# A change to a kernel

A Trainium2 kernel in raw Bass for eight cores. Each change is traced through the code before it is run; then its result is given, and at the end why.

## The inputs

From the reference program:

~~~python
D_MODEL = 1024
BATCH = 4
SEQ = 4096
DEPTH = 1
CHUNK = 64
D_MIX = D_MODEL
D_CONV = D_MIX // 2
CONV_HEADS = 8
CONV_WIDTH = 3
D_POOL = D_MIX - D_CONV
POOL_WINDOWS = (2, 4, 8, 16)
POOL_GROUPS = len(POOL_WINDOWS)
POOL_GC = D_POOL // POOL_GROUPS
D_FF = 2816
EPS = 1e-6
kernel_name = "hybrid_conv_pool_macaron_block"
def setup_inputs(seed: int = 0) -> dict:
    key = jax.random.key(seed)
    ks = jax.random.split(key, 20)
    f32 = jnp.float32
    def nrm(k, shape, fan_in):
        return jax.random.normal(k, shape, f32) * (fan_in ** -0.5)
    def gain(k, shape):
        return 1.0 + 0.02 * jax.random.normal(k, shape, f32)
    L = DEPTH
    return {
        "x": jax.random.normal(ks[0], (BATCH, SEQ, D_MODEL), f32),
        "norm_ffn1": gain(ks[1], (L, D_MODEL)),
        "ffn1_w_gate": nrm(ks[2], (L, D_MODEL, D_FF), D_MODEL),
        "ffn1_w_up": nrm(ks[3], (L, D_MODEL, D_FF), D_MODEL),
        "ffn1_w_down": nrm(ks[4], (L, D_FF, D_MODEL), D_FF),
        "norm_mix": gain(ks[5], (L, D_MODEL)),
        "w_in": nrm(ks[6], (L, D_MODEL, 3 * D_CONV + D_POOL), D_MODEL),
        "conv_w": nrm(ks[7], (L, CONV_WIDTH, D_CONV), CONV_WIDTH),
        "pool_w": nrm(ks[8], (L, POOL_GROUPS, POOL_GC, POOL_GC), POOL_GC),
        "pool_scale": gain(ks[9], (L, D_POOL)),
        "w_out": nrm(ks[10], (L, D_MIX, D_MODEL), D_MIX),
        "norm_ffn2": gain(ks[11], (L, D_MODEL)),
        "ffn2_w_gate": nrm(ks[12], (L, D_MODEL, D_FF), D_MODEL),
        "ffn2_w_up": nrm(ks[13], (L, D_MODEL, D_FF), D_MODEL),
        "ffn2_w_down": nrm(ks[14], (L, D_FF, D_MODEL), D_FF),
        "norm_final": gain(ks[15], (D_MODEL,)),
    }
~~~

## The kernel

This version passes the check below.

~~~python
import numpy as np
import concourse.bass as bass
import concourse.mybir as mybir
from contextlib import ExitStack
from concourse.bass_utils import run_bass_kernel_spmd
F32 = mybir.dt.float32
BF16 = mybir.dt.bfloat16
AF = mybir.ActivationFunctionType
ALU = mybir.AluOpType
D = 1024
DC = 8
DFF = 2816
FC = 22
HALO = 16
NCORE = 8
SEQ = 4096
EPS = 1e-6
WINDOWS = (2, 4, 8, 16)
WMAX = 512
TOK = (SEQ + HALO) // 2
WIDTHS = (512, 512, 512, 264, 256)
GROUPS = ((0, 1), (2, 3, 4))
XW = (520, 512, 512)
XHOME = ((0, 0), (1, 0), (2, 0), (0, 0), (0, 264))
XPIECES = (("l", "r"), ("a",), ("a",), ("l",), ("r",))
HPIECES = (("a",), ("l", "r"), ("a",), ("l",), ("r",))
WO_ORDER = (0, 1, 2, 4, 5, 6, 3, 7)
NSLOT = 6
SLOT = 4096
NROT = 6
NSQ = 6
NSILU = 3
G_FFN1, G_MIX, G_FFN2, G_FINAL = 0, 1, 2, 3
def _slab_table():
    tab = {}
    off = 0
    def put(name, n):
        nonlocal off
        tab[name] = (off, n)
        off += n
    for k in (1, 2):
        for s in range(11):
            put(("gu", k, s), 8 * 2 * 256)
        for d in range(8):
            put(("dn", k, d), FC * 128)
    put(("win", "u"), 8 * 512)
    for j in range(4):
        put(("win", j), 8 * 384)
    for s in range(2):
        put(("wo", s), 8 * 512)
    return tab, off
SLABS, WCOLS = _slab_table()
def _build_wstream(inp):
    w = np.empty((128, WCOLS), np.float32)
    def kview(m):
        K, N = m.shape
        return m.reshape(K // 128, 128, N).transpose(1, 0, 2)
    for k in (1, 2):
        wg = kview(np.asarray(inp[f"ffn{k}_w_gate"][0]))
        wu = kview(np.asarray(inp[f"ffn{k}_w_up"][0]))
        wd = kview(np.asarray(inp[f"ffn{k}_w_down"][0]))
        for s in range(11):
            off, n = SLABS[("gu", k, s)]
            blk = np.stack([wg[:, :, 256 * s:256 * (s + 1)], wu[:, :, 256 * s:256 * (s + 1)]], axis=2)
            w[:, off:off + n] = blk.reshape(128, n)
        for d in range(8):
            off, n = SLABS[("dn", k, d)]
            w[:, off:off + n] = wd[:, :, 128 * d:128 * (d + 1)].reshape(128, n)
    win = kview(np.asarray(inp["w_in"][0]))
    off, n = SLABS[("win", "u")]
    w[:, off:off + n] = win[:, :, 1536:2048].reshape(128, n)
    for j in range(4):
        off, n = SLABS[("win", j)]
        blk = np.stack([win[:, :, 0 + 128 * j:128 * (j + 1)],
                        win[:, :, 1024 + 128 * j:1024 + 128 * (j + 1)],
                        win[:, :, 512 + 128 * j:512 + 128 * (j + 1)]],
                       axis=2)
        w[:, off:off + n] = blk.reshape(128, n)
    wo = kview(np.asarray(inp["w_out"][0]))
    for s in range(2):
        off, n = SLABS[("wo", s)]
        w[:, off:off + n] = wo[:, :, 512 * s:512 * (s + 1)].reshape(128, n)
    return w
ENGS = ("pe", "act", "dve", "pool", "sp")
def ns_pe(w):
    return max(1.7 + w / 2.4, 100.0)
def ns_dve(w):
    return 160.0 + w / 0.96
def ns_stt(w):
    return 215.0 + w / 0.96
def ns_act(w):
    return 200.0 + w / 1.2
ISSUE = 600.0
DMA_LAT = 2000.0
DMA_RATE = 290.0
HOP = 120.0
PE_TAIL = 200.0
class Op:
    __slots__ = ("eng", "emit", "deps", "pos", "signal", "sigidx", "dma_key", "dma_cnt", "name", "waits",
                 "cost", "nbytes", "seq", "prio", "floating", "start", "done", "table")
    def __init__(self, eng, emit, name):
        self.eng = eng
        self.emit = emit
        self.deps = {}
        self.signal = False
        self.sigidx = 0
        self.dma_key = None
        self.dma_cnt = 0
        self.name = name
        self.waits = []
        self.done = None
        self.floating = False
        self.table = None
class Sched:
    def __init__(self):
        self.all = []
        self.ops = {e: [] for e in ENGS}
        self.last_writer = {}
        self.readers = {}
        self.dma_counts = {}
        self.pe_clock = 0.0
    def add(self, eng, emit, reads=(), writes=(), dma_key=None, name="", extra_deps=(), cost=0.0, nbytes=0,
            late=0.0, floating=False, table=None):
        op = Op(eng, emit, name)
        for dep in extra_deps:
            op.deps[dep] = "raw"
        for r in reads:
            w = self.last_writer.get(r)
            if w is not None:
                op.deps[w] = "raw"
        for r in writes:
            w = self.last_writer.get(r)
            if w is not None and w not in op.deps:
                op.deps[w] = "waw"
            for rd in self.readers.get(r, ()):
                if rd not in op.deps:
                    op.deps[rd] = "war"
        op.deps.pop(op, None)
        for r in reads:
            self.readers.setdefault(r, []).append(op)
        for r in writes:
            self.last_writer[r] = op
            self.readers[r] = []
        if dma_key is not None:
            op.dma_key = dma_key
            self.dma_counts[dma_key] = self.dma_counts.get(dma_key, 0) + 1
            op.dma_cnt = self.dma_counts[dma_key]
        op.cost, op.nbytes, op.floating, op.table = cost, nbytes, floating, table
        op.seq = len(self.all)
        op.prio = self.pe_clock + late
        if eng == "pe" and not floating:
            self.pe_clock += cost
        self.all.append(op)
        return op
    def order(self):
        users = {op: [] for op in self.all}
        missing = {}
        for op in self.all:
            missing[op] = len(op.deps)
            for d in op.deps:
                users[d].append(op)
        fixed = {e: [op for op in self.all if op.eng == e and not op.floating] for e in ("pe", "pool", "sp")}
        head = {e: 0 for e in fixed}
        free = {e: 0.0 for e in ENGS}
        ready = {}
        cand = {"act": [], "dve": [], "pe": []}
        table = None
        dma_free = 0.0
        def offer(op):
            t = 0.0
            for d, kind in op.deps.items():
                lat = 0.0 if d.eng == op.eng and d.dma_key is None else HOP
                if d.eng == "pe" and op.eng != "pe":
                    lat += PE_TAIL
                t = max(t, d.done + lat)
            ready[op] = t
            if op.eng in ("act", "dve") or op.floating:
                cand[op.eng].append(op)
        for op in self.all:
            if missing[op] == 0:
                offer(op)
        left = len(self.all)
        while left:
            best = None
            for e in ENGS:
                pick = None
                if e in fixed and head[e] < len(fixed[e]):
                    op = fixed[e][head[e]]
                    if missing[op] == 0:
                        pick = (max(free[e], ready[op]), op.prio, op.seq, op)
                for op in cand.get(e, ()):
                    key = (max(free[e], ready[op]), op.prio, op.seq, op)
                    if op.floating:
                        key = (key[0], -1.0, op.seq, op)
                    if pick is None or key[:3] < pick[:3]:
                        pick = key
                if pick is not None and (best is None or pick[0] < best[0]):
                    best = pick
            assert best is not None, [fixed[e][head[e]].name for e in fixed if head[e] < len(fixed[e])]
            start, op = best[0], best[3]
            e = op.eng
            op.start = start
            if op.dma_key is not None:
                free[e] = start + ISSUE
                dma_free = max(dma_free, start + ISSUE) + op.nbytes / DMA_RATE
                op.done = dma_free + DMA_LAT
            else:
                cost = op.cost
                if op.table is not None and op.table != table:
                    table = op.table
                    cost += 1300.0
                op.done = free[e] = start + cost
            if e in fixed and not op.floating:
                head[e] += 1
            else:
                cand[e].remove(op)
            op.pos = len(self.ops[e])
            self.ops[e].append(op)
            left -= 1
            for u in users[op]:
                missing[u] -= 1
                if missing[u] == 0:
                    offer(u)
    def plan(self):
        for eng in ENGS:
            maxpos = {}
            maxdma = {}
            for op in self.ops[eng]:
                for dep, kind in sorted(op.deps.items(), key=lambda kv: -kv[0].pos):
                    if dep.dma_key is not None:
                        if maxdma.get(dep.dma_key, 0) >= dep.dma_cnt:
                            continue
                        maxdma[dep.dma_key] = dep.dma_cnt
                        op.waits.append(dep)
                        continue
                    if dep.eng == eng:
                        if eng == "pe" or kind != "raw":
                            continue
                    if maxpos.get(dep.eng, -1) >= dep.pos:
                        continue
                    maxpos[dep.eng] = dep.pos
                    dep.signal = True
                    op.waits.append(dep)
        for eng in ENGS:
            n = 0
            for op in self.ops[eng]:
                if op.signal:
                    n += 1
                    op.sigidx = n
class TileD:
    def __init__(self, i):
        self.i = i
        self.name = "ABCDE"[i]
        self.W = WIDTHS[i]
        self.tok0 = sum(WIDTHS[:i])
        self.group = [k for k, g in enumerate(GROUPS) if i in g][0]
        self.col = sum(WIDTHS[j] for j in GROUPS[self.group] if j < i)
        self.xslot, self.xcol = XHOME[i]
        self.xpieces = XPIECES[i]
        self.pieces = HPIECES[i]
        self.is_first = i == 0
def build_program():
    nc = bass.Bass("TRN2", target_bir_lowering=False)
    xT = nc.dram_tensor("xT", [128, DC * TOK], F32, kind="ExternalInput").ap()
    wst = nc.dram_tensor("wst", [128, WCOLS], F32, kind="ExternalInput").ap()
    gains_d = nc.dram_tensor("gains", [128, 4, DC], F32, kind="ExternalInput").ap()
    convw_d = nc.dram_tensor("convw", [128, 4, 3], F32, kind="ExternalInput").ap()
    pscale_d = nc.dram_tensor("pscale", [128, 4], F32, kind="ExternalInput").ap()
    invc_d = nc.dram_tensor("invc", [128, 4, HALO], F32, kind="ExternalInput").ap()
    poolw_d = nc.dram_tensor("poolw", [128, 4, 128], F32, kind="ExternalInput").ap()
    outT = nc.dram_tensor("outT", [128, DC * TOK], F32, kind="ExternalOutput").ap()
    S = Sched()
    with ExitStack() as es:
        def sb(name, shape, dt):
            return es.enter_context(nc.sbuf_tensor(name, shape, dt))
        GCOLS = max(sum(WIDTHS[i] for i in g) for g in GROUPS)
        xs = [sb(f"xs{i}", [128, DC, w], F32) for i, w in enumerate(XW)]
        hb = sb("hb", [128, DC, GCOLS], BF16)
        hid = sb("hid", [128, FC, GCOLS], BF16)
        ring = sb("ring", [128, NSLOT, SLOT], BF16)
        sq = sb("sq", [128, NSQ, WMAX], F32)
        acc = sb("acc", [128, GCOLS], F32)
        sqf = sb("sqf", [128, 2, WMAX], BF16)
        rstd = sb("rstd", [128, GCOLS], F32)
        silu = sb("silu", [128, NSILU, WMAX], F32)
        gains = sb("gains_sb", [128, 4, DC], F32)
        convw = sb("convw_sb", [128, 4, 3], F32)
        pscale = sb("pscale_sb", [128, 4], F32)
        invc = sb("invc_sb", [128, 4, HALO], F32)
        poolw = sb("poolw_sb", [128, 4, 128], BF16)
        ones = sb("ones_sb", [128, 128], BF16)
        epsb = sb("eps_sb", [128, 1], F32)
        uext = sb("uext", [128, 2, HALO + WMAX], F32)
        zext = sb("zext", [128, 2, HALO + WMAX], F32)
        vsb = sb("vsb", [128, 2, WMAX], F32)
        t1b = sb("t1b", [128, 2, WMAX], F32)
        lvl = sb("lvl", [128, 2, HALO + WMAX], F32)
        uhalo = sb("uhalo", [128, 4, HALO], F32)
        zhalo = sb("zhalo", [128, 4, HALO], F32)
        t16 = sb("t16", [128, HALO], F32)
        banks = [es.enter_context(nc.psum_tensor(f"ps{i}", [128, WMAX], F32)) for i in range(8)]
        sem = {e: es.enter_context(nc.semaphore(f"sem_{e}")) for e in ("pe", "act", "dve")}
        dma_sems = {}
        def dsem(key):
            if key not in dma_sems:
                dma_sems[key] = es.enter_context(nc.semaphore("dma_" + "_".join(str(k) for k in key)))
            return dma_sems[key]
        ctr = {}
        def nxt(kind, n):
            v = ctr.get(kind, 0)
            ctr[kind] = (v + 1) % n
            return v
        def next_bank():
            return nxt("bank", NROT)
        def float_bank():
            return NROT + nxt("fbank", 8 - NROT)
        def x_ap(t, c, lo=0, hi=None):
            hi = t.W if hi is None else hi
            return xs[t.xslot][:, c, t.xcol + lo:t.xcol + hi]
        def x_reg(t, c):
            return [("x", t.xslot, c, p) for p in t.xpieces]
        def h_ap(t, c):
            return hb[:, c, t.col:t.col + t.W]
        def h_reg(t, c):
            return [("h", c, p) for p in t.pieces]
        def hid_ap(t, f, lo=0, hi=None):
            hi = t.W if hi is None else hi
            return hid[:, f, t.col + lo:t.col + hi]
        def hid_reg(t, f):
            return [("hid", f, p) for p in t.pieces]
        def rstd_ap(t):
            return rstd[:, t.col:t.col + t.W]
        def rstd_reg(t):
            return [("rstd", p) for p in t.pieces]
        def acc_ap(t):
            return acc[:, t.col:t.col + t.W]
        def acc_reg(t):
            return [("acc", p) for p in t.pieces]
        def hregs(t):
            return [r for c in range(DC) for r in h_reg(t, c)]
        slab_slot = {}
        def load_slab(name, parts=1, after=()):
            off, n = SLABS[name]
            slot = nxt("slot", NSLOT)
            assert slot not in slab_slot.values(), (name, slot, slab_slot)
            slab_slot[name] = slot
            step = n // parts
            for q in range(parts):
                S.add("pool",
                      lambda e, slot=slot, lo=q * step, hi=(q + 1) * step, off=off: e.dma_start(
                          out=ring[:, slot, lo:hi], in_=wst[:, off + lo:off + hi]),
                      writes=[("ring", slot, k) for k in range(4 // parts * q, 4 // parts * (q + 1))],
                      dma_key=("ring", slot, q), name=f"ld{name}", nbytes=128 * 4 * step,
                      extra_deps=after if q == 0 else ())
            return slot
        def ring_reg(slot):
            return [("ring", slot, q) for q in range(4)]
        def get_slab(name):
            return slab_slot[name] if name in slab_slot else load_slab(name)
        def mm_group(bank, W, pairs, reads, name="", fine_reads=None, floating=False):
            n = len(pairs)
            if fine_reads is None:
                def emit(pe, bank=bank, W=W, pairs=pairs):
                    ins = None
                    for i, (l, r) in enumerate(pairs):
                        ins = pe.matmul(banks[bank][:, 0:W], lhsT=l, rhs=r, start=(i == 0), stop=(i == n - 1))
                    return ins
                S.add("pe", emit, reads=reads, writes=[("ps", bank)], name=name, cost=n * ns_pe(W), floating=floating)
            else:
                for i, (l, r) in enumerate(pairs):
                    mm_one(bank, W, l, r, i == 0, i == n - 1, fine_reads[i], name)
        def mm_one(bank, W, l, r, start, stop, reads, name=""):
            S.add("pe", lambda pe, l=l, r=r, bank=bank, W=W, start=start, stop=stop: pe.matmul(
                banks[bank][:, 0:W], lhsT=l, rhs=r, start=start, stop=stop),
                reads=reads, writes=[("ps", bank)], name=name + "1", cost=ns_pe(W))
        def norm_accum(t, c):
            W = t.W
            i = nxt("sq", NSQ)
            S.add("act", lambda e, i=i, t=t, c=c: e.activation(out=sq[:, i, 0:t.W], in_=x_ap(t, c), func=AF.Square),
                  reads=x_reg(t, c), writes=[("sq", i)], name="sq", cost=ns_act(W))
            t.sq.append(i)
            if c == 0:
                return
            if c == 1:
                a, b = sq[:, t.sq[0], 0:W], sq[:, i, 0:W]
                rd = [("sq", t.sq[0]), ("sq", i)]
            else:
                a, b = acc_ap(t), sq[:, i, 0:W]
                rd = acc_reg(t) + [("sq", i)]
            if c == DC - 1:
                k = t.sqf = nxt("sqf", 2)
                o, wr = sqf[:, k, 0:W], [("sqf", k)]
            else:
                o, wr = acc_ap(t), acc_reg(t)
            S.add("dve", lambda e, a=a, b=b, o=o: e.tensor_tensor(out=o, in0=a, in1=b, op=ALU.add),
                  reads=rd, writes=wr, name="sqadd", cost=ns_dve(W))
        def norm_finish(t, gi, final=False, late=0.0, step=0.0):
            W = t.W
            bank = float_bank()
            k = t.sqf
            S.add("pe", lambda pe, bank=bank, k=k, W=W: pe.matmul(banks[bank][:, 0:W], lhsT=ones[:, :],
                                                                rhs=sqf[:, k, 0:W], start=True, stop=True),
                  reads=[("sqf", k), ("ones",)], writes=[("ps", bank)], name="ss", cost=ns_pe(W), floating=True)
            S.add("act", lambda e, t=t, bank=bank, W=W: e.activation(out=rstd_ap(t), in_=banks[bank][:, 0:W], func=AF.Ln,
                                                                     bias=epsb[:, 0:1], scale=1.0),
                  reads=[("ps", bank), ("eps",)], writes=rstd_reg(t), name="ln", cost=ns_act(W), table="ln")
            S.add("act", lambda e, t=t: e.activation(out=rstd_ap(t), in_=rstd_ap(t), func=AF.Exp, scale=-0.5),
                  reads=rstd_reg(t), writes=rstd_reg(t), name="exp", cost=ns_act(W), table="ln")
            for c in range(DC):
                o = x_ap(t, c) if final else h_ap(t, c)
                S.add("dve", lambda e, t=t, c=c, gi=gi, o=o: e.scalar_tensor_tensor(
                    out=o, in0=x_ap(t, c), scalar=gains[:, gi, c:c + 1], in1=rstd_ap(t),
                    op0=ALU.mult, op1=ALU.mult),
                    reads=x_reg(t, c) + rstd_reg(t) + [("c_gains",)], writes=x_reg(t, c) if final else h_reg(t, c),
                    name="fin" if final else "napply", cost=ns_stt(W), late=late + step * c)
                if final and c % 2 == 1:
                    store_chunks(t, c // 2)
            t.sq = []
        def store_chunks(t, q):
            o0 = t.tok0 * DC + 2 * q * t.W
            S.add("sp", lambda e, t=t, q=q, o0=o0: e.dma_start(
                out=outT[:, o0:o0 + 2 * t.W].rearrange("p (c w) -> p c w", c=2),
                in_=xs[t.xslot][:, 2 * q:2 * q + 2, t.xcol:t.xcol + t.W]),
                reads=x_reg(t, 2 * q) + x_reg(t, 2 * q + 1), writes=[("out", t.name, q)],
                dma_key=("st", t.xslot, t.xcol, q), name="store", nbytes=128 * 8 * t.W)
        def ffn_evac(t, f, bg, bu):
            W = t.W
            si = nxt("silu", NSILU)
            S.add("act", lambda e, si=si, bg=bg, W=W: e.activation(out=silu[:, si, 0:W], in_=banks[bg][:, 0:W],
                                                                 func=AF.Silu),
                  reads=[("ps", bg)], writes=[("silu", si)], name="silu", cost=ns_act(W), table="silu")
            S.add("dve", lambda e, si=si, bu=bu, W=W, t=t, f=f: e.tensor_tensor(
                out=hid_ap(t, f), in0=silu[:, si, 0:W], in1=banks[bu][:, 0:W], op=ALU.mult),
                reads=[("silu", si), ("ps", bu)], writes=hid_reg(t, f), name="hmul", cost=ns_dve(W))
        def gu_l(slot, kc, gu, fi):
            o = kc * 512 + gu * 256 + fi * 128
            return ring[:, slot, o:o + 128]
        def gu_chunkwise(s, slot, t):
            bl = [[next_bank(), next_bank()] for fi in range(2)]
            for kc in range(DC):
                for fi in range(2):
                    for gu in range(2):
                        mm_one(bl[fi][gu], t.W, gu_l(slot, kc, gu, fi), h_ap(t, kc), kc == 0, kc == DC - 1,
                               h_reg(t, kc) + [("ring", slot, kc // 2)], "gu")
            for fi in range(2):
                ffn_evac(t, 2 * s + fi, bl[fi][0], bl[fi][1])
        def gu_work(s, slot, t, fine):
            for fi in range(2):
                b = []
                for gu in range(2):
                    bank = next_bank()
                    b.append(bank)
                    fr = None
                    if fine and fi == 0:
                        fr = [h_reg(t, kc) + [("ring", slot, kc // 2)] for kc in range(DC)]
                    mm_group(bank, t.W, [(gu_l(slot, kc, gu, fi), h_ap(t, kc)) for kc in range(DC)],
                             hregs(t) + ring_reg(slot), name="gu", fine_reads=fr)
                ffn_evac(t, 2 * s + fi, b[0], b[1])
        def gateup(k, tiles, skew, chunkwise=(), hooks={}):
            work = [(s, tiles[0]) for s in range(skew)]
            for t in tiles[1:]:
                work += [(s, t) for s in range(skew)]
            for s in range(skew, 11):
                work += [(s, t) for t in tiles]
            left = {s: len(tiles) for s in range(11)}
            for n, (s, t) in enumerate(work):
                if n in hooks:
                    hooks[n]()
                slot = get_slab(("gu", k, s))
                if (s, t.i) in chunkwise:
                    gu_chunkwise(s, slot, t)
                else:
                    gu_work(s, slot, t, s == 0)
                left[s] -= 1
                if left[s] == 0:
                    del slab_slot[("gu", k, s)]
        def down(k, tiles, after):
            for half in range(2):
                for t in tiles:
                    W = t.W
                    for d in range(4 * half, 4 * half + 4):
                        slot = get_slab(("dn", k, d))
                        bank = next_bank()
                        mm_group(bank, W, [(ring[:, slot, fc * 128: fc * 128 + 128], hid_ap(t, fc)) for fc in range(FC)],
                                 [r for fc in range(FC) for r in hid_reg(t, fc)] + ring_reg(slot), name="down")
                        S.add("dve", lambda e, t=t, d=d, bank=bank, W=W: e.scalar_tensor_tensor(
                            out=x_ap(t, d), in0=banks[bank][:, 0:W], scalar=0.5, in1=x_ap(t, d),
                            op0=ALU.mult, op1=ALU.add),
                            reads=[("ps", bank)] + x_reg(t, d), writes=x_reg(t, d), name="xupd", cost=ns_stt(W))
                        norm_accum(t, d)
                    if half == 1:
                        after(t)
                for d in range(4 * half, 4 * half + 4):
                    del slab_slot[("dn", k, d)]
        def pooling(t, g, bank):
            W = t.W
            ub = nxt("uext", 2)
            S.add("act", lambda e, ub=ub, bank=bank, W=W: e.copy(out=uext[:, ub, HALO:HALO + W], in_=banks[bank][:, 0:W]),
                  reads=[("ps", bank)], writes=[("uext", ub)], name="ucopy", cost=ns_act(W))
            S.add("act", lambda e, ub=ub, g=g: e.copy(out=uext[:, ub, 0:HALO], in_=uhalo[:, g, :]),
                  reads=[("uhalo", g)], writes=[("uexth", ub)], name="uhalo_in", cost=ns_act(HALO))
            S.add("act", lambda e, ub=ub, g=g, W=W: e.copy(out=uhalo[:, g, :], in_=uext[:, ub, W:W + HALO]),
                  reads=[("uext", ub)], writes=[("uhalo", g)], name="uhalo_out", cost=ns_act(HALO))
            m = g + 1
            start = {m: HALO}
            for i in range(m, 1, -1):
                start[i - 1] = start[i] - (1 << (i - 1))
            prev_ap, prev_reg = (lambda lo, hi, ub=ub: uext[:, ub, lo:hi]), [("uext", ub), ("uexth", ub)]
            for i in range(1, m + 1):
                li = i % 2
                sh = 1 << (i - 1)
                lo = start[i]
                S.add("dve", lambda e, prev_ap=prev_ap, li=li, lo=lo, sh=sh, W=W: e.tensor_tensor(
                    out=lvl[:, li, lo:HALO + W], in0=prev_ap(lo, HALO + W), in1=prev_ap(lo - sh, HALO + W - sh), op=ALU.add),
                    reads=prev_reg, writes=[("lvl", li)], name="padd", cost=ns_dve(W))
                prev_ap, prev_reg = (lambda lo, hi, li=li: lvl[:, li, lo:hi]), [("lvl", li)]
            w = float(1 << m)
            po = 8 + g
            S.add("dve", lambda e, prev_ap=prev_ap, ub=ub, po=po, w=w, t=t, W=W: e.scalar_tensor_tensor(
                out=hid_ap(t, po), in0=prev_ap(HALO, HALO + W), scalar=1.0 / w, in1=uext[:, ub, HALO:HALO + W],
                op0=ALU.mult, op1=ALU.subtract),
                reads=prev_reg + [("uext", ub)], writes=hid_reg(t, po), name="pooled", cost=ns_stt(W))
            if t.is_first:
                S.add("dve", lambda e, prev_ap=prev_ap, g=g: e.tensor_tensor(
                    out=t16[:, :], in0=prev_ap(HALO, 2 * HALO), in1=invc[:, g, :], op=ALU.mult),
                    reads=prev_reg + [("c_invc",)], writes=[("t16",)], name="fix1", cost=ns_dve(HALO))
                S.add("dve", lambda e, ub=ub, po=po, t=t: e.tensor_tensor(
                    out=hid_ap(t, po, 0, HALO), in0=t16[:, :], in1=uext[:, ub, HALO:2 * HALO], op=ALU.subtract),
                    reads=[("t16",), ("uext", ub)], writes=hid_reg(t, po), name="fix2", cost=ns_dve(HALO))
        def conv(t, j, bv, bc, bb):
            W = t.W
            vb = nxt("vsb", 2)
            zb = nxt("zext", 2)
            tb = nxt("t1", 2)
            S.add("act", lambda e, vb=vb, bv=bv, W=W: e.copy(out=vsb[:, vb, 0:W], in_=banks[bv][:, 0:W]),
                  reads=[("ps", bv)], writes=[("vsb", vb)], name="vcopy", cost=ns_act(W))
            S.add("act", lambda e, zb=zb, j=j: e.copy(out=zext[:, zb, 0:HALO], in_=zhalo[:, j, :]),
                  reads=[("zhalo", j)], writes=[("zexth", zb)], name="zhalo_in", cost=ns_act(HALO))
            S.add("dve", lambda e, zb=zb, vb=vb, bc=bc, W=W: e.tensor_tensor(
                out=zext[:, zb, HALO:HALO + W], in0=vsb[:, vb, 0:W], in1=banks[bc][:, 0:W], op=ALU.mult),
                reads=[("vsb", vb), ("ps", bc)], writes=[("zext", zb)], name="z", cost=ns_dve(W))
            S.add("act", lambda e, zb=zb, j=j, W=W: e.copy(out=zhalo[:, j, :], in_=zext[:, zb, W:W + HALO]),
                  reads=[("zext", zb)], writes=[("zhalo", j)], name="zhalo_out", cost=ns_act(HALO))
            si = nxt("silu", NSILU)
            S.add("act", lambda e, si=si, bb=bb, W=W: e.copy(out=silu[:, si, 0:W], in_=banks[bb][:, 0:W]),
                  reads=[("ps", bb)], writes=[("silu", si)], name="bcopy", cost=ns_act(W))
            zr = [("zext", zb), ("zexth", zb)]
            S.add("dve", lambda e, zb=zb, tb=tb, j=j, W=W: e.tensor_scalar(
                out=t1b[:, tb, 0:W], in0=zext[:, zb, HALO - 2:HALO - 2 + W], scalar1=convw[:, j, 0:1], scalar2=None,
                op0=ALU.mult),
                reads=zr + [("c_convw",)], writes=[("t1", tb)], name="c0", cost=160.0 + W / 1.92)
            for k in (1, 2):
                S.add("dve", lambda e, zb=zb, tb=tb, j=j, k=k, W=W: e.scalar_tensor_tensor(
                    out=t1b[:, tb, 0:W], in0=zext[:, zb, HALO - 2 + k:HALO - 2 + k + W], scalar=convw[:, j, k:k + 1],
                    in1=t1b[:, tb, 0:W], op0=ALU.mult, op1=ALU.add),
                    reads=zr + [("t1", tb), ("c_convw",)], writes=[("t1", tb)], name="c12", cost=ns_stt(W))
            S.add("dve", lambda e, tb=tb, si=si, t=t, j=j, W=W: e.tensor_tensor(
                out=hid_ap(t, j), in0=t1b[:, tb, 0:W], in1=silu[:, si, 0:W], op=ALU.mult),
                reads=[("t1", tb), ("silu", si)], writes=hid_reg(t, j), name="ya", cost=ns_dve(W))
        def pool_mm(t, g):
            W = t.W
            bank = float_bank()
            mm_group(bank, W, [(poolw[:, g, :], hid_ap(t, 8 + g))], hid_reg(t, 8 + g) + [("poolw",)], name="poolmm",
                     floating=True)
            S.add("act", lambda e, t=t, g=g, bank=bank, W=W: e.mul(out=hid_ap(t, 4 + g), in_=banks[bank][:, 0:W],
                                                                 mul=pscale[:, g:g + 1]),
                  reads=[("ps", bank), ("c_pscale",)], writes=hid_reg(t, 4 + g), name="yb", cost=ns_act(W))
        def w_in(tiles):
            slot_u = load_slab(("win", "u"))
            slots_j = [load_slab(("win", j)) for j in range(4)]
            for t in tiles:
                for g in range(4):
                    bank = next_bank()
                    mm_group(bank, t.W, [(ring[:, slot_u, kc * 512 + g * 128: kc * 512 + g * 128 + 128], h_ap(t, kc))
                                         for kc in range(DC)], hregs(t) + ring_reg(slot_u), name="win_u",
                             fine_reads=([h_reg(t, kc) + ring_reg(slot_u) for kc in range(DC)] if g == 0 else None))
                    pooling(t, g, bank)
                    pool_mm(t, g)
                    bl = []
                    for q in range(3):
                        bank = next_bank()
                        slot = slots_j[g]
                        mm_group(bank, t.W, [(ring[:, slot, kc * 384 + q * 128: kc * 384 + q * 128 + 128], h_ap(t, kc))
                                             for kc in range(DC)], hregs(t) + ring_reg(slot), name="win_j")
                        bl.append(bank)
                    conv(t, g, bl[0], bl[1], bl[2])
            del slab_slot[("win", "u")]
            for j in range(4):
                del slab_slot[("win", j)]
        def w_out(tiles, after):
            slots = [load_slab(("wo", 0)), load_slab(("wo", 1))]
            for t in tiles:
                W = t.W
                for o in range(8):
                    slot = slots[o // 4]
                    oi = o % 4
                    bank = next_bank()
                    mm_group(bank, W, [(ring[:, slot, kc * 512 + oi * 128: kc * 512 + oi * 128 + 128], hid_ap(t, kc))
                                       for kc in WO_ORDER],
                             [r for kc in range(DC) for r in hid_reg(t, kc)] + ring_reg(slot), name="wout",
                             fine_reads=([hid_reg(t, kc) + ring_reg(slot) for kc in WO_ORDER] if o == 0 else None))
                    S.add("dve", lambda e, t=t, o=o, bank=bank, W=W: e.tensor_tensor(
                        out=x_ap(t, o), in0=banks[bank][:, 0:W], in1=x_ap(t, o), op=ALU.add),
                        reads=[("ps", bank)] + x_reg(t, o), writes=x_reg(t, o), name="xadd", cost=ns_dve(W))
                    norm_accum(t, o)
                after(t)
            del slab_slot[("wo", 0)]
            del slab_slot[("wo", 1)]
        S.add("dve", lambda e: e.memset(ones[:, :], 1.0 / D), writes=[("ones",)], name="ones", cost=170)
        S.add("dve", lambda e: e.memset(epsb[:, :], EPS), writes=[("eps",)], name="eps", cost=60)
        for g in range(4):
            S.add("dve", lambda e, g=g: e.memset(uhalo[:, g, :], 0.0), writes=[("uhalo", g)], name="uz", cost=60)
            S.add("dve", lambda e, g=g: e.memset(zhalo[:, g, :], 0.0), writes=[("zhalo", g)], name="zz", cost=60)
        S.add("act", lambda e: e.activation(out=t16[:, 0:1], in_=epsb[:, 0:1], func=AF.Ln), reads=[("eps",)], writes=[("t16",)],
              name="warm", cost=250, table="ln")
        tiles = [TileD(i) for i in range(len(WIDTHS))]
        groups = [[tiles[i] for i in g] for g in GROUPS]
        for t in tiles:
            t.sq = []
        def load_const(dst, src, reg, k, eng="sp"):
            S.add(eng, lambda e: e.dma_start(out=dst, in_=src), writes=[reg], dma_key=("c", k), name="ldc", nbytes=16384)
        def load_x(t, after=()):
            ops = []
            for q in range(4):
                o0 = t.tok0 * DC + 2 * q * t.W
                ops.append(S.add("sp", lambda e, t=t, q=q, o0=o0: e.dma_start(
                    out=xs[t.xslot][:, 2 * q:2 * q + 2, t.xcol:t.xcol + t.W],
                    in_=xT[:, o0:o0 + 2 * t.W].rearrange("p (c w) -> p c w", c=2)),
                    writes=x_reg(t, 2 * q) + x_reg(t, 2 * q + 1), dma_key=("x", t.xslot, t.xcol, q), name="ldx",
                    nbytes=128 * 8 * t.W, extra_deps=after if q == 0 else ()))
            return ops
        def initial_norm(t, late=0.0, step=0.0):
            for c in range(DC):
                norm_accum(t, c)
            norm_finish(t, G_FFN1, late=late, step=step)
        A, B, C, Dt, E = tiles
        load_const(gains[:, :, :], gains_d[:, :, :], ("c_gains",), 0)
        load_x(A)
        xb = load_x(B)
        load_slab(("gu", 1, 0), parts=4, after=[xb[2]])
        load_slab(("gu", 1, 1), parts=2)
        load_slab(("gu", 1, 2))
        load_const(convw[:, :, :], convw_d[:, :, :], ("c_convw",), 1)
        load_const(pscale[:, :], pscale_d[:, :], ("c_pscale",), 2)
        load_const(invc[:, :, :], invc_d[:, :, :], ("c_invc",), 3)
        initial_norm(A)
        initial_norm(B)
        gateup(1, [A, B], 1, chunkwise=[(0, 0)])
        load_const(poolw[:, :, :], poolw_d[:, :, :], ("poolw",), 4, eng="pool")
        down(1, [A, B], lambda t: norm_finish(t, G_MIX))
        mark = S.all[-1]
        w_in([A, B])
        w_out([A, B], lambda t: norm_finish(t, G_FFN2))
        gateup(2, [A, B], 3)
        load_x(C, after=[[op for op in S.all if op.name == "gu"][-40]])
        def end1(t):
            norm_finish(t, G_FINAL, final=True, step=800.0)
            if t is A:
                load_x(Dt)
                load_x(E)
        initial_norm(C)
        down(2, [A, B], end1)
        gateup(1, [C, Dt, E], 4, hooks={1: lambda: initial_norm(Dt, step=300.0), 2: lambda: initial_norm(E, step=300.0)})
        down(1, [C, Dt, E], lambda t: norm_finish(t, G_MIX))
        w_in([C, Dt, E])
        w_out([C, Dt, E], lambda t: norm_finish(t, G_FFN2))
        gateup(2, [C, Dt, E], 3)
        down(2, [C, Dt, E], lambda t: norm_finish(t, G_FINAL, final=True, step=(0.0 if t is E else 500.0)))
        S.add("sp", lambda e: None, reads=[("out", t.name, q) for t in tiles for q in range(4)], name="final")
        S.order()
        S.plan()
        global _LAST_SCHED
        _LAST_SCHED = S
        with nc.Block() as block:
            def run(eng_name, e):
                for op in S.ops[eng_name]:
                    for dep in op.waits:
                        if dep.dma_key is not None:
                            e.wait_ge(dsem(dep.dma_key), 16 * dep.dma_cnt)
                        else:
                            e.wait_ge(sem[dep.eng], dep.sigidx)
                    ins = op.emit(e)
                    if ins is None:
                        continue
                    if op.dma_key is not None:
                        ins.then_inc(dsem(op.dma_key), 16)
                    elif op.signal:
                        ins.then_inc(sem[op.eng], 1)
            @block.tensor
            def _(e):
                run("pe", e)
            @block.scalar
            def _(e):
                run("act", e)
            @block.vector
            def _(e):
                run("dve", e)
            @block.gpsimd
            def _(e):
                run("pool", e)
            @block.sync
            def _(e):
                run("sp", e)
    return nc
_PROGRAM = None
_LAST_SCHED = None
def _prep_inputs(inp):
    x = np.asarray(inp["x"], np.float32)
    wst = _build_wstream(inp)
    gains = np.stack([np.asarray(inp["norm_ffn1"][0]), np.asarray(inp["norm_mix"][0]),
                      np.asarray(inp["norm_ffn2"][0]), np.asarray(inp["norm_final"])], axis=0)
    gains = np.ascontiguousarray(gains.reshape(4, DC, 128).transpose(2, 0, 1)).astype(np.float32)
    convw = np.ascontiguousarray(np.asarray(inp["conv_w"][0]).reshape(3, 4, 128).transpose(2, 1, 0)).astype(np.float32)
    pscale = np.ascontiguousarray(np.asarray(inp["pool_scale"][0]).reshape(4, 128).T).astype(np.float32)
    poolw = np.ascontiguousarray(np.asarray(inp["pool_w"][0]).transpose(1, 0, 2)).astype(np.float32)
    t1 = np.arange(1, HALO + 1, dtype=np.float32)
    invc = np.stack([1.0 / np.minimum(t1, float(w)) for w in WINDOWS], axis=0)
    invc = np.ascontiguousarray(np.broadcast_to(invc[None], (128, 4, HALO))).astype(np.float32)
    in_maps = []
    for core in range(NCORE):
        b, h = core // 2, core % 2
        src = x[b, h * (SEQ - TOK):h * (SEQ - TOK) + TOK, :].reshape(TOK, DC, 128)
        parts, lo = [], 0
        for w in WIDTHS:
            parts.append(src[lo:lo + w].transpose(2, 1, 0).reshape(128, DC * w))
            lo += w
        in_maps.append({
            "xT": np.ascontiguousarray(np.concatenate(parts, axis=1)), "wst": wst, "gains": gains, "convw": convw,
            "pscale": pscale, "invc": invc, "poolw": poolw,
        })
    return in_maps
def kernel(**inputs):
    global _PROGRAM
    if _PROGRAM is None:
        _PROGRAM = build_program()
    in_maps = _prep_inputs(inputs)
    res = run_bass_kernel_spmd(_PROGRAM, in_maps, core_ids=list(range(NCORE)))
    out = np.empty((4, SEQ, D), np.float32)
    for core in range(NCORE):
        b, h = core // 2, core % 2
        o = res.results[core]["outT"]
        lo = 0
        for w in WIDTHS:
            blk = o[:, DC * lo:DC * (lo + w)].reshape(128, DC, w).transpose(2, 1, 0).reshape(w, D)
            skip = max(0, HALO * h - lo)
            out[b, h * (SEQ - TOK) + lo + skip:h * (SEQ - TOK) + lo + w] = blk[skip:]
            lo += w
    return out
~~~

## The check

Each version is built for the chip and then run in the instruction-level simulator with its race detector on. The run must end, and the outputs must be finite and agree with the reference within bounds. A version can fail by a data race, a semaphore race, a deadlock, NaN or inf, wrong values, a read of memory that it has not written, or a refusal by the build. The simulator fills memory that was never written with NaN and refuses most reads of bytes that still belong to an earlier tile. The race detector takes semaphore waits and drains, with what follows from them, as order. Queue order serves between TensorE's matmuls and transposes, except in the row-tile case below; on another engine it does not order a compute instruction's write after an earlier compute instruction's read, whatever the distance. It also counts as data races, when nothing orders them, two engines on one PSUM bank and 32-partition quadrant, reads included; two matmuls from different row tiles of one tiling mode into one bank and quadrant; and two Pool instructions in which different Q7 cores both read or both write the same 16 partitions, the cores being counted from each operand's start partition. A wait on an engine's compute instruction covers its earlier compute instructions. Most reads of SBUF or PSUM bytes last written under another tensor's name are refused, padding included.

## Change 1, to the kernel above

~~~diff
--- before.py
+++ after.py
@@ -169,7 +169,7 @@
         def offer(op):
             t = 0.0
             for d, kind in op.deps.items():
-                lat = 0.0 if d.eng == op.eng and d.dma_key is None else HOP
+                lat = (0.0 if op.eng == "pe" else 60.0) if d.eng == op.eng and d.dma_key is None else HOP
                 if d.eng == "pe" and op.eng != "pe":
                     lat += PE_TAIL
                 t = max(t, d.done + lat)
@@ -234,7 +234,7 @@
                         op.waits.append(dep)
                         continue
                     if dep.eng == eng:
-                        if eng == "pe" or kind != "raw":
+                        if eng == "pe":
                             continue
                     if maxpos.get(dep.eng, -1) >= dep.pos:
                         continue
@@ -278,8 +278,8 @@
         hb = sb("hb", [128, DC, GCOLS], BF16)
         hid = sb("hid", [128, FC, GCOLS], BF16)
         ring = sb("ring", [128, NSLOT, SLOT], BF16)
-        sq = sb("sq", [128, NSQ, WMAX], F32)
-        acc = sb("acc", [128, GCOLS], F32)
+        sq = sb("sq", [128, NSQ, WMAX], BF16)
+        acc = sb("acc", [128, GCOLS], BF16)
         sqf = sb("sqf", [128, 2, WMAX], BF16)
         rstd = sb("rstd", [128, GCOLS], F32)
         silu = sb("silu", [128, NSILU, WMAX], F32)
@@ -393,7 +393,7 @@
             else:
                 o, wr = acc_ap(t), acc_reg(t)
             S.add("dve", lambda e, a=a, b=b, o=o: e.tensor_tensor(out=o, in0=a, in1=b, op=ALU.add),
-                  reads=rd, writes=wr, name="sqadd", cost=ns_dve(W))
+                  reads=rd, writes=wr, name="sqadd", cost=160.0 + W / 1.92)
         def norm_finish(t, gi, final=False, late=0.0, step=0.0):
             W = t.W
             bank = float_bank()
@@ -545,10 +545,9 @@
             S.add("act", lambda e, si=si, bb=bb, W=W: e.copy(out=silu[:, si, 0:W], in_=banks[bb][:, 0:W]),
                   reads=[("ps", bb)], writes=[("silu", si)], name="bcopy", cost=ns_act(W))
             zr = [("zext", zb), ("zexth", zb)]
-            S.add("dve", lambda e, zb=zb, tb=tb, j=j, W=W: e.tensor_scalar(
-                out=t1b[:, tb, 0:W], in0=zext[:, zb, HALO - 2:HALO - 2 + W], scalar1=convw[:, j, 0:1], scalar2=None,
-                op0=ALU.mult),
-                reads=zr + [("c_convw",)], writes=[("t1", tb)], name="c0", cost=160.0 + W / 1.92)
+            S.add("act", lambda e, zb=zb, tb=tb, j=j, W=W: e.mul(
+                out=t1b[:, tb, 0:W], in_=zext[:, zb, HALO - 2:HALO - 2 + W], mul=convw[:, j, 0:1]),
+                reads=zr + [("c_convw",)], writes=[("t1", tb)], name="c0", cost=ns_act(W))
             for k in (1, 2):
                 S.add("dve", lambda e, zb=zb, tb=tb, j=j, k=k, W=W: e.scalar_tensor_tensor(
                     out=t1b[:, tb, 0:W], in0=zext[:, zb, HALO - 2 + k:HALO - 2 + k + W], scalar=convw[:, j, k:k + 1],
@@ -568,14 +567,21 @@
         def w_in(tiles):
             slot_u = load_slab(("win", "u"))
             slots_j = [load_slab(("win", j)) for j in range(4)]
+            def u_work(t, g):
+                bank = next_bank()
+                mm_group(bank, t.W, [(ring[:, slot_u, kc * 512 + g * 128: kc * 512 + g * 128 + 128], h_ap(t, kc))
+                                     for kc in range(DC)], hregs(t) + ring_reg(slot_u), name="win_u",
+                         fine_reads=([h_reg(t, kc) + ring_reg(slot_u) for kc in range(DC)] if g == 0 else None))
+                pooling(t, g, bank)
+                pool_mm(t, g)
             for t in tiles:
+                early = t is tiles[-1]
+                if early:
+                    for g in range(4):
+                        u_work(t, g)
                 for g in range(4):
-                    bank = next_bank()
-                    mm_group(bank, t.W, [(ring[:, slot_u, kc * 512 + g * 128: kc * 512 + g * 128 + 128], h_ap(t, kc))
-                                         for kc in range(DC)], hregs(t) + ring_reg(slot_u), name="win_u",
-                             fine_reads=([h_reg(t, kc) + ring_reg(slot_u) for kc in range(DC)] if g == 0 else None))
-                    pooling(t, g, bank)
-                    pool_mm(t, g)
+                    if not early:
+                        u_work(t, g)
                     bl = []
                     for q in range(3):
                         bank = next_bank()
@@ -645,7 +651,7 @@
         load_const(invc[:, :, :], invc_d[:, :, :], ("c_invc",), 3)
         initial_norm(A)
         initial_norm(B)
-        gateup(1, [A, B], 1, chunkwise=[(0, 0)])
+        gateup(1, [A, B], 1, chunkwise=[(0, 0), (0, 1)])
         load_const(poolw[:, :, :], poolw_d[:, :, :], ("poolw",), 4, eng="pool")
         down(1, [A, B], lambda t: norm_finish(t, G_MIX))
         mark = S.all[-1]
@@ -660,7 +666,7 @@
                 load_x(E)
         initial_norm(C)
         down(2, [A, B], end1)
-        gateup(1, [C, Dt, E], 4, hooks={1: lambda: initial_norm(Dt, step=300.0), 2: lambda: initial_norm(E, step=300.0)})
+        gateup(1, [C, Dt, E], 5, chunkwise=[(0, 3), (0, 4)], hooks={1: lambda: initial_norm(Dt, step=300.0), 2: lambda: initial_norm(E, step=300.0)})
         down(1, [C, Dt, E], lambda t: norm_finish(t, G_MIX))
         w_in([C, Dt, E])
         w_out([C, Dt, E], lambda t: norm_finish(t, G_FFN2))
~~~

### Trace

1. The diff in order.
   - `offer`: same-engine latency in the ordering model becomes 60 on engines other than PE.
   - `plan`: same-engine WAR and WAW dependencies now also produce waits on ACT and DVE semaphores.
   - `sq` [128,6,512] and `acc` [128,1032] become BF16; the `sqadd` cost changes.
   - `c0` moves from DVE `tensor_scalar` to ACT `mul`; it touches `zext`, `t1b` and `convw`.
   - `w_in`: a helper `u_work`; for the last tile, all four u groups come first. This alters the order of banks 0-5, 6-7 and the `uext` slots.
   - `gateup(1,[A,B])` makes (0,1) chunkwise; `gateup(1,[C,Dt,E])` takes skew 5 and chunkwise (0,3),(0,4). This touches ring slots and banks.

2. The 60 in `offer` feeds only `ready[op]`, so it changes the picked order. Can any order break a dependency? An op is offered only once `missing[u] == 0`. Every dependency has a lower `seq`, and the fixed PE, Pool and SP lists run in `seq` order, so the lowest-`seq` op left can always be picked. The assertion cannot fire.

3. New waits: `if eng == "pe": continue`. Could an engine wait on its own later increment? `S.ops[eng]` is filled in picked order, and a dependency is picked before its user, so `dep.pos < op.pos` on one engine. `sigidx` is counted along that same list, so the awaited increment is always issued earlier. All cross-engine waits likewise point back in one total order, so no cycle forms. DMA dependencies are taken by the earlier branch with `16 * dma_cnt`. Compute semaphores keep one incrementing engine each, one per signalling instruction.

4. Does the `maxpos` skip stay sound with more kinds in it? It skips when a later-or-equal position on that engine has already been waited for, and a wait on an engine's instruction covers the earlier ones. The added waits only add order: for example `uhalo_out` (writes `uhalo`) after `uhalo_in` (reads it), both on ACT, now gets an explicit wait.

5. BF16 buffers. Writers: ACT Square into `sq[:, i, 0:W]`. Readers: `sqadd`. First trip c=0 fills one slot; c=1 adds `sq[t.sq[0]]` and the new slot into `acc`; middle c=4 does acc+sq into acc at identical addresses; last c=7 writes `sqf`, already BF16 before the change. Legal types? A DVE add with BF16 output already existed for `sqf`, in SBUF, and ACT writing 2-byte data to SBUF is not a PSUM write. Base addresses are even. Slots: eight squares over six slots, where the seventh Square carries a WAR on the `sqadd` that read slot 0's successor chain, through region `("sq", i)`.

6. Accuracy: seven roundings of about 2^-9 relative, then the `ones` matmul averages 128 partitions in fp32, with 1/1024 exact in BF16. Rounding errors are mostly independent across partitions, so the mean square moves by well under 0.1 percent and rstd by half that. hb, hid and all weights are BF16, with larger errors. Do final outputs feel it more? The final norm multiplies by the same rstd; the shift is a fraction of a BF16 ulp.

7. `c0` on ACT: `e.mul(out=t1b, in_=zext[14:14+W], mul=convw[:, j, 0:1])`. The form with a [128,1] fp32 multiplier is the one `yb` uses with `pscale`. The Trainium skill (ScalarE: Activation LUTs) allows a per-partition pointer scale. Bytes read: columns 14-15 from `zhalo_in`, 16 up to 13+W from `z`; both regions are in `zr`, so all are written before the read. `c_convw` is read, so ACT now waits for that DMA.

8. `t1b` hazards: c0 writes `("t1", tb)`; its earlier readers are `c12` and `ya` on DVE two conv calls back, giving cross-engine WAR waits. `c12` then has a RAW on ACT. `zext` slot reuse: `z` for call n+2 depends on readers of `("zext", zb)`, which include c0 on ACT and both c12. `zhalo_in` rewriting columns 0-15 depends on `("zexth", zb)` readers, c0 among them. No access has lost its ordering.

9. `w_in([A,B])`: for A, g by g as before. For B, four `u_work` calls, then four win_j triples. Starting at bank b, B uses b..b+3 for u, then b+4, b+5, b for g=0's triple. Is bank b still read by `ucopy`? The mm writing `("ps", b)` carries a WAR on that ACT read, recorded by `reads=[("ps", bank)]`. Each bank has a single reader instruction per use, so no ACT/DVE overlap on one bank.

10. `uhalo[g]` chain: A's g=0..3 all precede B's in emission, so B's `uhalo_in` reads A's tail; within C, D, E the last tile is still last. `uext` has two slots: B g=2 reuses g=0's slot, and `ucopy` waits on `padd`, `pooled` and `uhalo_out` readers. hid rows 8+g, 4+g and 0..3 are disjoint among the reordered calls, and columns differ between tiles.

11. Floating `poolmm` alternates banks 6 and 7 with `ss`. Four in a row give 6,7,6,7; the third has a WAR on the first's `yb` read. Being one-op groups in their own banks, they may sit between accumulating matmuls elsewhere: the clear of `first_mm` stays within its own bank, per the skill's PSUM page.

12. Chunkwise (0,1): A takes four banks, say 0-3, and B takes 4,5,0,1. B's first matmul to bank 0 waits for A's `silu` read, emitted earlier by `ffn_evac`. Accumulations stay in four different banks, each `start` at kc=0 and `stop` at kc=7. `t.i` 3 and 4 are Dt and E, whose h pieces "l" and "r" match columns 512-775 and 776-1031.

13. Skew 5: C s0..s4, Dt s0..s4, E s0..s4. Live slabs: five in consecutive slots of six. After E s0..s4 the entries are deleted, `left` having reached 0, so s5 takes the sixth slot and s6 the first; the assertion `slot not in slab_slot.values()` holds. Hooks 1 and 2 run during C's part, before Dt starts at n=5. The loads keep their name sequence, so the DMA keys are unchanged. A reload's region WAW waits out the prior DMA on that slot.

14. `[op ... "gu"][-40]` selects from gateup(2), with more than 40 grouped entries in its s≥1 work; `load_x(C)` is unaffected. Lambdas bind slot, t, g and bank by default or by function-local names, so the helper captures nothing stale. SBUF use falls.

15. Weighing: no fault has been found. The riskiest new access is ACT's c0 on `zext` and `t1b`, now crossing engines; `reads=zr + [("c_convw",)], writes=[("t1", tb)]` closes it. The remaining doubt is BF16 accumulation against the output bound, judged small. The version is expected to pass.

Verdict before the run: it passes the check (chance of passing: 90 in 100).

### Result

The version passed the check.

## Why change 1 passed

A near version failed with a data race:

~~~text
RaceCondition: Single-core race (core 0)
WRITE(lvl) without proper synchronization with prior op READ(lvl) which is DVE instruction #561, but this WRITE is only synchronized with DVE instructions through #560.
Prior Instruction I-9744 : DVE TensorScalarPtr out=[dt.bfloat16@hid_set+10832:[[22704, 128], [1, 264]]] in=[dt.float32@lvl_set+544:[[1056, 128], [1, 264]], 0.125, dt.float32@uext_set+16:[[1056, 128], [1, 264]]] op0=AluOpType.mult reverse0=False op1=AluOpType.subtract reverse1=False apply_transpose=False is_tensor_scalar_addr=False is_scalar_tensor_tensor=True is_tensor_tensor_scan=False negate_second_output=False  update:S[sem_dve]++1
[cut]
~~~

From that version to this one (the hunks that bear on the fault; 4 others are left out):

~~~diff
--- before.py
+++ after.py
@@ -235,5 +235,5 @@
                         continue
                     if dep.eng == eng:
-                        if eng == "pe" or kind != "raw":
+                        if eng == "pe":
                             continue
                     if maxpos.get(dep.eng, -1) >= dep.pos:
~~~

The easiest place to break was reuse of `lvl` on DVE. `pooling` writes it through `li = i % 2`, reads it in `pooled`, and for g = 0, 1 and 2 the next call writes the same slot again: a same-engine WAR. The check states the deciding rule: off TensorE, queue order does not order a write after an earlier read.

The near version kept `if eng == "pe" or kind != "raw":`, so that WAR got no wait. Its message names DVE #561: hid offset 10832 = 10*1032 + 512 is row 10, tile Dt, so the `pooled` of g = 2. It reads lvl offset 544 = 528 + 16, slot 1. The later write waits on DVE only through #560. It is not printed; likely it is g = 3's first `padd`, which writes slot 1.

The passing version has `if eng == "pe":`, so the writer, or a DVE instruction ahead of it, waits on that read or on a later DVE instruction. The message places the race on Dt, which in the printed code is not the last tile of its group, so it does not tie the race to the four `u_work` calls in a row.

The earlier passing kernel also had the skip. Likely its DVE order put some RAW wait, such as `c12` on a DVE `c0`, between read and write; which one is not shown.

On a chip. No chip run of this version is shown, and a pass in the simulator leaves that open.

The trace in hindsight. The forecast was right. Steps 3 and 4 decided it: WAR dependencies on DVE now become waits, and the `maxpos` skip stays sound. Neither step, nor step 10, follows `lvl`, the buffer the near version raced on; step 15 named `c0` as the riskiest access instead.

Step 5 is false in "the `sqadd` that read slot 0's successor chain": the reader is the c == 1 `sqadd`, which reads slot `t.sq[0]` itself. Step 4's "now gets an explicit wait" rests on a guess about order: if `ucopy` is picked after `uhalo_in`, a wait on `ucopy` covers both.

Step 6's error size was an estimate; the pass settles it for these inputs and bounds. Its "seven roundings" counts only the adds and leaves out the rounding of each square, which `sq` now also stores as BF16, and "all weights are BF16" is false for `convw`, which is F32.

To carry over. When a scheduler reorders non-TensorE work or an instruction moves to another engine, check that each scratch buffer's next write on the same engine waits for the previous read, since the race detector does not take queue order for that.
